# A change to a kernel

A Trainium2 kernel in raw Bass. Each change is traced through the code before it is run; then its result is given, and at the end why.

## The inputs

From the reference program:

~~~python
D_MODEL = 1024
BATCH = 1
SEQ = 256
DEPTH = 2
N_MIXERS = 2
N_META = 16
GDN_HEADS = 8
GDN_HEAD_DIM = 128
GDN_WIDTH = GDN_HEADS * GDN_HEAD_DIM
GDN_CONV = 4
CHUNK = 64
META_PAD = (-N_META) % CHUNK
SC_WIDTH = D_MODEL
SC_CONV = 3
D_FF = 2816
FFN_CONV = 3
N_LAYERS_A = (DEPTH + 1) // 2
N_LAYERS_B = DEPTH // 2
ALPHA = (2.0 * DEPTH) ** 0.25
BETA_INIT = (8.0 * DEPTH) ** -0.25
LN_EPS = 1e-5
RMS_EPS = 1e-6
L2_EPS = 1e-6
Q_BLOCK = 128
P_DIM = 256
MLA_HEADS = 8
MLA_NOPE = 64
MLA_ROPE = 32
MLA_V = 64
Q_LORA = 256
KV_LORA = 256
ROPE_BASE = 10000.0
SB_HEADS = 8
SB_DIM = 64
FOX_HEADS = 16
FOX_DIM = 64
D_FF_2 = ((-(-8 * D_MODEL // 3)) + 255) // 256 * 256
DEEPNORM_ALPHA = (2.0 * DEPTH) ** 0.25
DEEPNORM_BETA = (8.0 * DEPTH) ** -0.25
N_EVEN = (DEPTH + 1) // 2
N_ODD = DEPTH // 2
IN_A = Q_LORA + KV_LORA + MLA_ROPE
IN_B = 3 * SB_HEADS * SB_DIM
IN_C = 3 * FOX_HEADS * FOX_DIM + FOX_HEADS
MIX_A = MLA_HEADS * MLA_V + SB_HEADS * SB_DIM
def setup_inputs(seed=0):
    out = dict(first_inputs(seed))
    for name, value in second_inputs(seed + 1).items():
        if name != "x":
            out[name + "_2"] = value
    return out
def setup_inputs(seed=0):
    import zlib
    import numpy as np
    out = dict(_drawn_inputs(seed))
    spreads = {}
    factors = {'a_norm': 8.0, 'a_q_norm_2': 8.0, 'a_kv_norm_2': 8.0, 'ple_b_gate_2': 8.0}
    for name, (base, spread) in spreads.items():
        noise = np.random.default_rng([zlib.crc32(name.encode()), seed]).standard_normal(out[name].shape)
        drawn = base * np.exp(spread * noise) if base else spread * noise
        out[name] = __import__('jax').numpy.asarray(drawn.astype(out[name].dtype))
    for name, factor in factors.items():
        out[name] = (out[name] * factor).astype(out[name].dtype)
    return out
~~~

## The kernel

This version passes the check below. Parts that the changes do not touch are left out, as marked.

~~~python
from contextlib import ExitStack
import numpy as np
import concourse.bass as bass
from concourse import mybir
F32 = mybir.dt.float32
F32R = mybir.dt.float32r
ALU = mybir.AluOpType
ACT = mybir.ActivationFunctionType
AX = mybir.AxisListType.X
P = 128
D = 1024
KT = D // P
SEQ, META = 256, 16
L = SEQ + META
# ... lines 15 to 29 left out
U = {}
NU = 0
for _n, _c in _SIZES:
    U[_n] = NU
# ... lines 34 to 58 left out
ROWS = ["a_out", "down0", "b_out", "down1", "m_out", "down2", "f_out", "down3"]
ROW_UNITS = [dict(_SIZES)[_n] for _n in ROWS]
ROW_BASE = {}
_at = 0
for _n, _c in zip(ROWS, ROW_UNITS):
# ... lines 64 to 72 left out
LAST_ORDER = [_last_order(n) for n in range(8)]
X_SETS = ["h0", "gdn", "ln0", "ln1", "b", "ln2", "ln3", "x3", "att", "ln4", "ln5", "ple", "fox", "ln6", "ln7"]
X_HI_BEFORE, X_LO_BEFORE = {}, {}
_hi = _lo = 0
for _n in X_SETS:
    X_HI_BEFORE[_n], X_LO_BEFORE[_n] = _hi, _lo
# ... lines 79 to 109 left out
def build(nc, w, wba, h0, par, ca, cb, cs, pin, out):
    with ExitStack() as ctx:
        sems = {}
        def S(name):
            if name not in sems:
                sems[name] = ctx.enter_context(nc.semaphore(name))
            return sems[name]
# ... lines 117 to 122 left out
        both = sb("both", [P, 2 * KT, L])
        r, sq = both[:, 0:KT, :], both[:, KT:2 * KT, :]
        wide_v = both[:, :, :].rearrange("p a n -> p (a n)")[:, 0:4 * D].rearrange("p (i a n) -> p i a n", i=2, n=P)
        x_hi = sb("x_hi", [P, KT, L], F32R)
        x_lo = sb("x_lo", [P, KT, L], F32R)
# ... lines 128 to 150 left out
        def C(name, rows=slice(0, P), n=None):
            n = dict(_CONST_A)[name] if n is None else n
# ... lines 153 to 238 left out
        def q_d(hd, rows=slice(0, P), cols=slice(0, SEQ)):
            if hd < 8:
                return (x_hi if hd < 4 else x_lo)[rows, 4 + hd % 4, cols]
# ... lines 242 to 275 left out
            return misc[b]
        def freed(name):
            return S(f"misc{BANK_USE[name][0]}_free")
        def was_read(eng, name):
            b, n = BANK_USE[name]
            eng.wait_ge(S(f"misc{b}_free"), n + 1)
        def by_block(t):
            return t.rearrange("p a (b c) -> p a b c", c=SUB)
        def block_of(n):
            return C("heads").unsqueeze(1).unsqueeze(3).to_broadcast([P, n, 8, SUB])
        def one_head(base, hd, sign=0):
            at, rows = (0, slice(0, 40)) if base == 0 else (8, slice(64, P))
            return pick[rows, 16 * sign + at + hd:16 * sign + at + hd + 1].to_broadcast([rows.stop - rows.start, P])
        def two_parts(i, base):
            return rows_r[0:40, i, :] if base == 0 else rows_r[64:P, i, :]
        @block.sync
        def _(sp):
            sp.dma_start(ba_raw[:, :, :], wba).then_inc(S("raw0"), 16)
            for c in range(4):
                sp.dma_start(h[:, 2 * c:2 * c + 2, :], h0[:, 2 * c:2 * c + 2, :]).then_inc(S(f"h0_in{c}"), 16)
            for u in range(1, RING):
                sp.dma_start(raw[:, u, :], w[u]).then_inc(S(f"raw{u}"), 16)
                if u == 2:
                    sp.dma_start(prm[:, :], par).then_inc(S("prm_in"), 16)
            n = (NU - RING) // RING
            with sp.Fori(0, n) as i:
                for b in range(RING):
                    sp.wait_ge(S("lo_ready"), i * RING + (b + 1))
                    sp.dma_start(raw[:, b, :], w[bass.ds(i * RING + (RING + b), 1)].rearrange("a p n -> (a p) n")
                                 ).then_inc(S(f"raw{b}"), 16)
            for u in range(RING + n * RING, NU):
                sp.wait_ge(S("lo_ready"), u - RING + 1)
                sp.dma_start(raw[:, u % RING, :], w[u]).then_inc(S(f"raw{u % RING}"), 16)
            for m in range(KT):
                sp.wait_ge(S("ple_h"), KT + m + 1)
                sp.dma_start(out[:, m, :], h[:, m, 0:SEQ]).then_inc(S("stored"), 16)
            sp.wait_ge(S("stored"), 16 * KT)
        def units(eng, u0, n, body):
            pre = RING if u0 < RING < n else 0
            full = (n - pre) // RING
            full = full if full > 1 else 0
            for b in range(pre):
                body(u0 + b, u0 + b, b)
            if full:
                with eng.Fori(0, full) as i:
                    for b in range(RING):
                        body(i * RING + (u0 + pre + b), u0 + pre + b, i * RING + (pre + b))
            for b in range(pre + full * RING, n):
                body(u0 + b, u0 + b, b)
        def at(t, j, cols=slice(None)):
            return t[:, j, cols] if isinstance(j, int) else t[:, bass.ds(j, 1), cols].rearrange("p a n -> p (a n)")
        @block.tensor
        def _(pe):
            def start_unit(u, s, wait_acc=True):
                pe.wait_ge(S("hi_ready"), u + 1)
                if wait_acc and s >= RING:
                    pe.wait_ge(S("acc_used"), u - (RING - 1))
            def three(o, wh, wl, xh, xl, first, last):
                pe.matmul(o, wh, xh, start=first, stop=False)
                pe.matmul(o, wh, xl, start=False, stop=False)
                return pe.matmul(o, wl, xh, start=False, stop=last)
            def rounded(o, wh, xh, xl, first):
                pe.matmul(o, wh, xh, start=first, stop=False)
                pe.matmul(o, wh, xl, start=False, stop=False)
            def panels(u0, n, N, x_set=None, x=(x_hi, x_lo), off=0, narrow=0):
                def columns(s):
                    return slice(off + narrow * ((s - u0) % 2), N)
                def body(u, s, j, x_before=None):
                    slot = s % RING
                    start_unit(u, s)
                    cols = columns(s)
                    o = acc[slot][:, 0:cols.stop - cols.start]
                    for k in range(KT):
                        if x_before is not None:
                            pe.wait_ge(S("x_ready"), x_before + k + 1)
                        rounded(o, w_hi[:, slot, k * P:k * P + P], x[0][:, k, cols], x[1][:, k, cols], k == 0)
                    pe.wait_ge(S("lo_ready"), u + 1)
                    for k in range(KT):
                        mm = pe.matmul(o, w_lo[:, slot, k * P:k * P + P], x[0][:, k, cols], start=False, stop=(k == KT - 1))
                    mm.then_inc(S("unit_done"), 1)
# ... lines 356 to 362 stand in the diff
                    for q, u in enumerate((u0, u0 + 1)):
                        if i == 0:
                            pe.wait_ge(S("lo_ready"), u + 1)
                        pe.matmul(acc[u % RING][:, 0:N - narrow * q], w_lo[:, u % RING, k * P:k * P + P], x[0][:, k, narrow * q:N], start=False, stop=False)
                for i, k in enumerate(order):
                    c = slice(k * P, k * P + P)
                    for q, u in enumerate((u0, u0 + 1)):
                        if i == 0:
                            pe.wait_ge(S("hi_ready"), u + 1)
                            pe.wait_ge(S("acc_used"), released + q if released < u0 else u0)
                            pe.wait_ge(S("x_hi"), hi + 1)
                        elif q == 0:
                            pe.wait_ge(S("x_hi"), hi + i + 1)
                        o = acc[u % RING][:, 0:N - narrow * q]
                        mm = pe.matmul(o, w_hi[:, u % RING, c], x[0][:, k, narrow * q:N], start=(i == 0), stop=False)
                        if i == q == 0 and owed[0]:
                            mm.then_inc(S("unit_done"), 1)
                            owed[0] = 0
                    if i >= 2:
                        remainders(i - 2)
                    if i == 2 and between is not None:
                        variance(*between)
                remainders(KT - 2)
                remainders(KT - 1)
# ... lines 387 to 392 stand in the diff
                            mm.then_inc(S("unit_done"), 1)
            def four_by_tile(u0, N, x_set, x):
                def remainder(u):
                    pe.wait_ge(S("lo_ready"), u + 1)
                    for k in range(KT):
                        mm = pe.matmul(acc[u % RING][:, 0:N], w_lo[:, u % RING, k * P:k * P + P], x[0][:, k, 0:N], start=False, stop=(k == KT - 1))
                    mm.then_inc(S("unit_done"), 1)
                for k in range(KT):
                    pe.wait_ge(S("x_ready"), X_LO_BEFORE[x_set] + k + 1)
                    for u in range(u0, u0 + 3):
                        if k == 0:
                            start_unit(u, u)
                        rounded(acc[u % RING][:, 0:N], w_hi[:, u % RING, k * P:k * P + P], x[0][:, k, 0:N], x[1][:, k, 0:N], k == 0)
                start_unit(u0 + 3, u0 + 3)
                for k in range(KT):
                    rounded(acc[(u0 + 3) % RING][:, 0:N], w_hi[:, (u0 + 3) % RING, k * P:k * P + P], x[0][:, k, 0:N], x[1][:, k, 0:N], k == 0)
                for u in range(u0, u0 + 4):
                    remainder(u)
            def spin(n, o):
                for _ in range(n):
                    pe.matmul(o[:, 0:512], spun[:, :], spun[:, :].unsqueeze(1).to_broadcast([P, 4, P]), start=True, stop=True)
            owed = [0]
            def variance(n, N):
# ... lines 416 to 423 stand in the diff
            def row_stage(n, N, operand):
                u0, nk = U[ROWS[n]], ROW_UNITS[n]
                def parts(u, s, k, m):
                    c = slice(m * P, m * P + P)
                    xh, xl = operand(k, N)
                    return bank[m][:, 0:N], w_hi[:, s % RING, c], w_lo[:, s % RING, c], xh, xl
                def ready(u, k):
                    pe.wait_ge(S("hi_ready"), u + 1)
                    if nk == FT:
                        pe.wait_ge(S("a_ready"), k + (FT * (n // 2) + 3))
                    else:
                        pe.wait_ge(S("x_ready"), k + (X_LO_BEFORE[("gdn", "b", "att", "fox")[n // 2]] + 1))
                def row(u, s, k, banks, first):
                    for m in banks:
                        o, wh, wl, xh, xl = parts(u, s, k, m)
                        rounded(o, wh, xh, xl, first)
                    pe.wait_ge(S("lo_ready"), u + 1)
                    for m in banks:
                        o, wh, wl, xh, xl = parts(u, s, k, m)
                        mm = pe.matmul(o, wl, xh, start=False, stop=False)
                    return mm
                def one(u, s, k):
                    ready(u, k)
                    row(u, s, k, DOWN_ORDER, False).then_inc(S("unit_done"), 1)
                for k in range(3):
                    ready(u0 + k, k)
                    row(u0 + k, u0 + k, k, DOWN_ORDER[:4], k == 0)
                pe.wait_ge(S("o_split"), KT * (n // 2 - 1)) if n in (4, 6) else pe.wait_ge(S("acc_used"), u0)
                for k in range(3):
                    row(u0 + k, u0 + k, k, DOWN_ORDER[4:], k == 0).then_inc(S("unit_done"), 1)
                full = (nk - 7) // RING
                if full:
                    with pe.Fori(0, full) as i:
                        for b in range(RING):
                            one(i * RING + (u0 + 3 + b), u0 + 3 + b, i * RING + (3 + b))
                for k in range(3 + RING * full, nk - 2):
                    one(u0 + k, u0 + k, k)
                ready(u0 + nk - 2, nk - 2)
                ready(u0 + nk - 1, nk - 1)
                pe.wait_ge(S("lo_ready"), u0 + nk)
                for j, m in enumerate(LAST_ORDER[n]):
                    mm = three(*parts(u0 + nk - 2, u0 + nk - 2, nk - 2, m), False, False)
                    if j == KT - 1:
                        mm.then_inc(S("unit_done"), 1)
                    three(*parts(u0 + nk - 1, u0 + nk - 1, nk - 1, m), False, True).then_inc(S("bank_done"), 1)
                owed[0] = 1
            def mixed(k, N):
                return x_hi[:, M_ORDER[k], 0:N], x_lo[:, M_ORDER[k], 0:N]
            def hidden(k, N):
                return at(a_hi, k, slice(0, N)), at(a_lo, k, slice(0, N))
            def tile_of_x(k, N):
                return x_hi[:, k, 0:N], x_lo[:, k, 0:N]
            def tile_of_y(k, N):
                return yb_hi[:, k, 0:N], yb_lo[:, k, 0:N]
            def ups(n, u0, N):
                split_x = (x2[:, :, 0:N], x2[:, :, N:2 * N])
                after_norm(n, u0, N, 2)
                panels(u0 + 2, 2 * RAW_CONV - 2, N + 2, narrow=2)
                pe.wait_ge(S("x2_ready"), KT * (n // 2 + 1))
                panels(u0 + 2 * RAW_CONV, 36 - 2 * RAW_CONV, N, None, split_x, narrow=2)
                mean_of_h(n + 1, N)
                panels(u0 + 36, 2 * FT - 36, N, None, split_x, narrow=2)
                pe.wait_ge(S("hm_set"), n + 2)
            def high_and_low(u0, n):
                def body(u, s, j):
                    slot = s % RING
                    start_unit(u, s)
                    o = acc[slot]
                    for k in range(KT - 1):
                        pe.matmul(o[:, 0:2 * SEQ], w_hi[:, slot, k * P:k * P + P], x2[:, k, 0:2 * SEQ], start=(k == 0), stop=False)
                    pe.wait_ge(S("lo_ready"), u + 1)
                    for k in range(KT):
                        pe.matmul(o[:, 0:SEQ], w_lo[:, slot, k * P:k * P + P], x2[:, k, 0:SEQ], start=False, stop=False)
                    pe.matmul(o[:, 0:2 * SEQ], w_hi[:, slot, D - P:D], x2[:, KT - 1, 0:2 * SEQ], start=False, stop=True).then_inc(S("unit_done"), 1)
                units(pe, u0, n, body)
            def plain_ups(n, u0):
                after_norm(n, u0, SEQ)
                panels(u0 + 2, 2 * RAW_PAIRS - 2, SEQ + 2)
                pe.wait_ge(S("x2_ready"), KT * (n // 2 + 1))
                high_and_low(u0 + 2 * RAW_PAIRS, 36 - 2 * RAW_PAIRS)
# ... lines 504 to 511 left out
            for k in range(KT):
                pe.wait_ge(S("x_hi"), k // 2 + 1)
                pe.matmul(ba, w_hi[:, ba_slot, k * P:k * P + P], x_hi[:, k, 0:L], start=(k == 0), stop=False)
                pe.matmul(ba, w_lo[:, ba_slot, k * P:k * P + P], x_hi[:, k, 0:L], start=False, stop=False)
            for k in range(KT):
                pe.wait_ge(S("x_ready"), 2 * (k // 2) + 2)
                mm = pe.matmul(ba, w_hi[:, ba_slot, k * P:k * P + P], x_lo[:, k, 0:L], start=False, stop=(k == KT - 1))
# ... lines 519 to 785 left out
            def tokens(u0, tiles, xh, xl, banks, part=None):
                n = tiles // 2
                for j in range(n) if part is None else part:
# ... lines 789 to 822 left out
            first_pair(U["m_sbqk"], SEQ, "x3", X3_ORDER, U["m_sbqk"] - 3, y3)
# ... lines 824 to 960 left out
            def ffn_and_ple(i, n, up, dn, proj, gate):
# ... lines 962 to 965 left out
                else:
# ... lines 967 to 971 left out
                    first_pair(gate, SEQ + 2, f"ln{n}", LAST_ORDER[n], dn + 5, between=(n, SEQ))
# ... lines 973 to 996 left out
        def _(act):
# ... lines 998 to 1022 left out
            def layer_norm(n, N):
                u0, nk = U[ROWS[n]], ROW_UNITS[n]
                full = (nk - 8) // RING
                for j in range(2):
                    act.wait_ge(S("unit_done"), u0 + j + 1)
                    if j == 0:
                        g0 = PC[f"ln_b{n}"]
                        A(x_hi[:, :, N:N + 1], prm[:, g0:g0 + 8].unsqueeze(2), ACT.Copy).then_inc(S("b_hi"), 1)
# ... lines 1031 to 1040 left out
                for j, m in enumerate(LAST_ORDER[n]):
# ... lines 1042 to 1045 left out
                    A(x_hi[:, m, 0:N], r[:, m, 0:N], ACT.Copy, scale=par_col(f"ln_g{n}", m)).then_inc(S("x_hi"), 1)
# ... lines 1047 to 1071 left out
            for k in range(4):
                act.wait_ge(S(f"h0_in{k}"), 16)
                A(x_hi[:, 2 * k:2 * k + 2, :], h[:, 2 * k:2 * k + 2, :], ACT.Copy).then_inc(S("x_hi"), 1)
# ... lines 1075 to 1209 left out
            A(x_hi[:, :, PART[0]], r[:, :, PART[0]], ACT.Copy).then_inc(S("x_hi_early"), 1)
            act.wait_ge(S("unit_done"), U["proj0"] + 1)
            split(U["proj0"] + RING, U["proj0"] + RING)
            for i in range(2):
                act.wait_ge(S("o_gated"), i + 2)
                A(x_hi[:, 4 * i:4 * i + 4, PART[1]], r[:, 4 * i:4 * i + 4, PART[1]], ACT.Copy).then_inc(S("x_hi"), 4)
# ... lines 1216 to 1224 left out
            act.wait_ge(S("x_ready"), 2 * KT)
# ... lines 1226 to 1242 left out
            def up_phase(u0, N, conv):
# ... lines 1244 to 1265 left out
                def pair(u, s, j):
# ... lines 1267 to 1272 left out
                    if conv is not None:
# ... lines 1274 to 1283 left out
                    if conv is None:
# ... lines 1285 to 1299 left out
                with act.Fori(0, (18 - first) // 2) as i:
                    for b in range(2):
                        (whole_pair if conv is None else conv_pair)(i * RING + (u0 + 2 * first + 2 * b), u0 + 2 * first + 2 * b, i * 2 + (first + b))
                mean_read(2 * ups[0] + 1, N)
                for j in range(18, FT):
                    if conv is None:
# ... lines 1306 to 1326 left out
            def yb_high(k):
                act.wait_ge(S("b_done"), k + 1)
                A(yb_hi[:, k, 0:N_B], r[:, k, 0:N_B], ACT.Copy).then_inc(S("x_hi"), 1)
# ... lines 1330 to 1349 left out
            def x3_high(k):
# ... lines 1351 to 1356 left out
                a.then_inc(S("x_hi"), 1)
# ... lines 1358 to 1444 left out
            def o_high(m, ob, pvs):
                act.wait_ge(S("pv_done"), pvs)
                A(x_hi[:, ob + m, 0:SEQ], acc[m % 4][:, 0:SEQ], ACT.Copy).then_inc(S("x_hi"), 1)
# ... lines 1448 to 1454 left out
            def mla_high(m):
                act.wait_ge(S("pv_done"), 2 * m + 2)
                A(x_hi[:, m, 0:SEQ], acc[2 + m % 2][:, 0:SEQ], ACT.Copy).then_inc(S("x_hi"), 1)
# ... lines 1458 to 1472 left out
            def sb_high(m):
                act.wait_ge(S("sb_pv"), 2 * m + 2)
                A(x_hi[:, 4 + m, 0:SEQ], acc[m % 2][:, 0:SEQ], ACT.Copy).then_inc(S("x_hi"), 1)
# ... lines 1476 to 1498 left out
            def y_copy(k):
                act.wait_ge(S("ple_h"), k + 1)
                A(yp_hi[:, k, 0:SEQ], h[:, k, 0:SEQ], ACT.Copy).then_inc(S("x_hi"), 1)
# ... lines 1502 to 1593 left out
        def _(dve):
# ... lines 1595 to 1612 left out
            def layer_norm(n, N, off):
                u0, nk = U[ROWS[n]], ROW_UNITS[n]
# ... lines 1615 to 1628 left out
                V.tensor_tensor(x_lo[:, :, N:N + 1], prm[:, g0:g0 + 8].unsqueeze(2), x_hi[:, :, N:N + 1].bitcast(F32), ALU.subtract)
                def low(j):
                    m = LAST_ORDER[n][j]
                    dve.wait_ge(S("x_hi"), x_hi_n[0] + j + 1)
                    V.scalar_tensor_tensor(out=x_lo[:, m, 0:N], in0=r[:, m, 0:N], scalar=par_col(f"ln_g{n}", m), in1=x_hi[:, m, 0:N].bitcast(F32), op0=ALU.mult, op1=ALU.subtract).then_inc(S("x_ready"), 1)
                for j, m in enumerate(LAST_ORDER[n]):
# ... lines 1635 to 1666 left out
            for k in range(0, KT, 2):
                dve.wait_ge(S("x_hi"), k // 2 + 1)
                V.tensor_tensor(x_lo[:, k:k + 2, :], h[:, k:k + 2, :], x_hi[:, k:k + 2, :].bitcast(F32), ALU.subtract).then_inc(S("x_ready"), 2)
# ... lines 1670 to 1923 left out
            V.tensor_tensor(x_lo[:, :, PART[0]], r[:, :, PART[0]], x_hi[:, :, PART[0]].bitcast(F32), ALU.subtract)
# ... lines 1925 to 1928 left out
            for i in range(2):
                x_hi_n[0] += 4
                dve.wait_ge(S("x_hi"), x_hi_n[0])
                V.tensor_tensor(x_lo[:, 4 * i:4 * i + 4, PART[1]], r[:, 4 * i:4 * i + 4, PART[1]], x_hi[:, 4 * i:4 * i + 4, PART[1]].bitcast(F32), ALU.subtract).then_inc(S("x_ready"), 4)
# ... lines 1933 to 1949 left out
            def up_phase(u0, N, conv):
# ... lines 1951 to 1967 left out
                def second_half(gate, u, s, j):
                    times_rstd(gate, u + 1, s + 1, N, 2 if conv is not None else 0).then_inc(S("ffn_tg"), 1)
                    dve.wait_ge(S("ffn_tg"), j + (scaled + 1))
                    dve.sem_inc(S("acc_used"), 1)
                def pair(u, s, j):
                    par = (s - u0) // 2 % 2
                    M = N - 2 if conv is not None else N
# ... lines 1975 to 1978 left out
                    if conv is not None:
# ... lines 1980 to 1996 left out
                if conv is None:
# ... lines 1998 to 2017 left out
            def y_low(k):
                x_hi_n[0] += 1
                dve.wait_ge(S("x_hi"), x_hi_n[0])
                V.tensor_tensor(yb_lo[:, k, 0:N_B], r[:, k, 0:N_B], yb_hi[:, k, 0:N_B].bitcast(F32), ALU.subtract).then_inc(S("x_ready"), 1)
# ... lines 2022 to 2067 left out
            dve.wait_ge(S("x_ready"), X_LO_BEFORE["x3"])
# ... lines 2069 to 2084 left out
            for k in X3_ORDER:
                x_hi_n[0] += 1
                dve.wait_ge(S("x_hi"), x_hi_n[0])
# ... lines 2088 to 2092 left out
                v.then_inc(S("x_ready"), 1)
# ... lines 2094 to 2178 left out
            def o_low(m, ob):
                x_hi_n[0] += 1
                dve.wait_ge(S("x_hi"), x_hi_n[0])
                if m:
                    dve.wait_ge(S("o_split"), KT + m)
                    dve.sem_inc(S("x_ready"), 1)
                V.tensor_tensor(x_lo[:, ob + m, 0:SEQ], acc[m % 4][:, 0:SEQ], x_hi[:, ob + m, 0:SEQ].bitcast(F32), ALU.subtract).then_inc(S("o_split"), 1)
# ... lines 2186 to 2209 left out
            def mixed_low(tile, bank):
                x_hi_n[0] += 1
                dve.wait_ge(S("x_hi"), x_hi_n[0])
                V.tensor_tensor(x_lo[:, tile, 0:SEQ], bank[:, 0:SEQ], x_hi[:, tile, 0:SEQ].bitcast(F32), ALU.subtract).then_inc(S("o_split"), 1)
                mixed_n[0] += 1
                dve.wait_ge(S("o_split"), mixed_n[0])
                dve.sem_inc(S("x_ready"), 1)
# ... lines 2217 to 2253 left out
            def ffn_and_ple(i, n, up, dn, proj, gate):
# ... lines 2255 to 2266 left out
                def low_of(k):
                    if i == 0:
                        dve.wait_ge(S("x_hi"), X_HI_BEFORE["ple"] + k + 1)
                        V.tensor_tensor(yp_lo[:, k, 0:SEQ], h[:, k, 0:SEQ], yp_hi[:, k, 0:SEQ].bitcast(F32), ALU.subtract).then_inc(S("x_ready"), 1)
# ... lines 2271 to 2322 left out
            dve.sem_inc(S("x_ready"), 1)
# ... lines 2324 to 2326 left out
        def _(pool):
            pool.sem_inc(S("a_ready"), 2)
            G = nc.gpsimd
            def squares(n, N):
                order = LAST_ORDER[n]
                for j in range(1, KT):
# ... lines 2333 to 2335 left out
                    G.tensor_tensor(hs[:, 0:N], (sq[:, order[0]] if j == 1 else hs)[:, 0:N], sq[:, order[j], 0:N], ALU.add).then_inc(S("sq_added"), 1)
# ... lines 2337 to 2377 left out
                    G.tensor_tensor(a_lo[:, j, 0:M], av[:, j % 2, 0:M], a_hi[:, j, 0:M].bitcast(F32), ALU.subtract).then_inc(S("a_ready"), 1)
                    if i >= 2:
                        for k in range(2 * j, min(2 * j + 2, KT)):
                            low_half(k)
                    else:
                        for k in range(2) if j == 0 else range(j + 1, min(j + 2, KT)):
                            low_half(k)
                        if j < KT // 2:
                            times(KT // 2 + j)
                    if KT <= j < 2 * KT - 1:
                        add_up(2 * i + 1, j - KT, N)
                for j in range(KT):
                    centre(2 * i + 1, j, N)
            G.memset(w_lo[:, U["ba"] % RING, :].bitcast(F32), 0.0).then_inc(S("ba_lo_zero"), 1)
            G.memset(kqv[:, 8:16, 0:OFF_Q], 0.0).then_inc(S("q_zero"), 1)
            for c in (2, 3):
                pool.wait_ge(S(f"h0_in{c}"), 16)
            pool.wait_ge(S("con_in"), 16)
            pool.wait_ge(S("con_g_in"), 16)
            G.tensor_copy(masks[:, 0, :], C("ident"))
            G.tensor_copy(masks[:, 1, :], C("causal"))
            G.tensor_copy(pick[:, :], C("pick"))
            G.tensor_copy(masks[:, 2, :], C("meta")).then_inc(S("masks_set"), 1)
            for j in range(HEADS_A):
                pool.wait_ge(S("kqv_silu"), j + 1)
                G.tensor_tensor(sq[:, j, :], kqv[:, j, :], kqv[:, j, :], ALU.mult).then_inc(S("k_squared"), 1)
                for a in (2 * j, 2 * j + 1) if j < 4 else ():
                    if a < KT - 1:
                        add_up(0, a, L)
            def pack(i, j0):
                G.tensor_copy(packed[:, i, :].rearrange("p (a n) -> p a n", a=8), kqv[:, j0:j0 + 8, CHUNK[0]]).then_inc(S("packed"), 1)
            pack(0, 0)
            was_read(pool, "ss_k")
            def square_q(j):
                pool.wait_ge(S("kqv_silu"), 8 + j + 1)
                G.tensor_tensor(sq[:, j, :], kqv[:, 8 + j, :], kqv[:, 8 + j, :], ALU.mult).then_inc(S("q_squared"), 1)
            for j in range(3):
                square_q(j)
            for b in range(5):
                ps = slice(4 * b - 3, 4 * b + 1) if b else slice(0, 1)
                was_read(pool, f"kk{b}")
                G.tensor_tensor(by_block(Y[:, ps, :]), by_block(E[:, ps, :]), block_of(ps.stop - ps.start), ALU.mult).then_inc(S("e_masked"), 1)
            square_q(3)
            def z_low(i):
                u = U["z"] + i
                pool.wait_ge(S("hi_ready"), u + 1)
                pool.wait_ge(S("lo_ready"), u)
                G.tensor_tensor(w_lo[:, u % RING, :], raw[:, u % RING, :], w_hi[:, u % RING, :].bitcast(F32), ALU.subtract).then_inc(S("lo_ready"), 1)
            for i in (7, 8):
                z_low(i)
            pool.wait_ge(S("own_inverse"), 1)
            G.tensor_tensor(by_block(Y[:, GROUPS[1], :]), y_own[:, GROUPS[1], :].unsqueeze(2).to_broadcast([P, 6, 8, SUB]), block_of(6), ALU.mult).then_inc(S("y_mid_set"), 1)
            pool.wait_ge(S("y_set"), 2)
            for i in (9, 10):
                z_low(i)
            for j in range(4, HEADS_A):
                square_q(j)
            for j in range(KT):
                centre(0, j, L)
            pool.wait_ge(S("p0_in"), 16)
            G.tensor_copy(p0_hi[:, :, :], p0_raw[:, :, :]).then_inc(S("p0_hi"), 1)
            pool.wait_ge(S("p0_hi"), 1)
            G.tensor_tensor(p0_lo[:, :, :], p0_raw[:, :, :], p0_hi[:, :, :].bitcast(F32), ALU.subtract).then_inc(S("p0_split"), 1)
            pool.wait_ge(S("kqv_silu"), 24)
            squares(0, N_MIX)
            low_parts(0, 0, N_MIX, N_FFN0)
            squares(1, N_FFN0)
            for k in range(KT):
                if k >= 2:
                    pool.wait_ge(S("b_done"), k // 2)
                G.tensor_tensor(h[:, k, 0:N_FFN0], r[:, k, 0:N_FFN0], rstd[:, 0:N_FFN0], ALU.mult).then_inc(S("ln_h1"), 1)
            kept[0] += 1
            pool.wait_ge(S("ln_h"), KT * 2)
            for j in range(KT - 1):
                add_up(2, j, N_FFN0)
            pool.wait_ge(S("b_done"), KT)
            for j in range(KT):
                centre(2, j, N_FFN0)
            pool.wait_ge(S("p_hi"), 1)
            G.tensor_tensor(p_lo[:, :, :], p_raw, p_hi[:, :, :].bitcast(F32), ALU.subtract).then_inc(S("p_split"), 1)
            squares(2, N_B)
            low_parts(1, 2, N_B, N_FFN1)
            squares(3, SEQ)
            for k in range(4, KT):
                G.tensor_tensor(r[:, k, 0:SEQ], r[:, k, 0:SEQ], rstd[:, 0:SEQ], ALU.mult).then_inc(S("ln_times"), 1)
            for k in range(4, KT):
                pool.wait_ge(S("ln_times"), k - 3)
                G.tensor_scalar(h[:, k, 0:SEQ], r[:, k, 0:SEQ], par_col("ln_g3", k), par_col("ln_b3", k), ALU.mult, ALU.add).then_inc(S("ln_h"), 1)
            G.memset(q_sl[:, :, :].bitcast(F32), 0.0).then_inc(S("q_sl_zero"), 1)
            for k in range(4):
                pool.wait_ge(S("ln_scaled"), k + 1)
                G.tensor_scalar(h[:, k, 0:SEQ], r[:, k, 0:SEQ], par_col("ln_b3", k), None, ALU.add).then_inc(S("ln_h"), 1)
            pool.wait_ge(S("ln_h"), KT * 4)
            for j in range(KT - 1):
                add_up(4, j, SEQ)
            pool.wait_ge(S("rope_in"), 2)
            for hd in range(8):
                G.tensor_copy(k_m[64:96, hd, :], rope_t[64:96, 0, :]).then_inc(S("k_rope"), 1)
            pool.wait_ge(S("x_ready"), X_LO_BEFORE["x3"] + KT)
            pool.wait_ge(S("c_sum"), 2)
            pool.wait_ge(S("k_rope"), 8)
            for i in range(2):
                G.memset(wide_v[:, i, :, :], 0.0).then_inc(S("v_zero"), 1)
            pool.wait_ge(S("v_zero"), 2)
            pool.wait_ge(S("o_split"), KT)
            for j in range(KT):
                centre(4, j, SEQ)
            for n in range(2):
                squares(4 + 2 * n, SEQ)
                low_parts(2 + n, 4 + 2 * n, SEQ, SEQ)
                squares(5 + 2 * n, SEQ)
                for k in range(KT):
                    G.tensor_tensor(h[:, k, 0:SEQ], r[:, k, 0:SEQ], rstd[:, 0:SEQ], ALU.mult).then_inc(S("ln_h1"), 1)
                kept[0] += 1
                if n == 0:
                    pool.wait_ge(S("ple_h"), KT)
                    for j in range(KT - 1):
                        add_up(6, j, SEQ)
                    G.memset(dn[:, :].bitcast(F32), 0.0).then_inc(S("fox_zero"), 1)
                    pool.wait_ge(S("fox_zero"), 1)
                    halves = ((0, slice(64, 128)), (1, slice(0, 64)))
                    for odd, half in halves:
                        for a, (tiles, n) in ((0, (x_hi[half, 4 + odd:8:2, 0:SEQ], 2)), (4, (x_lo[half, 4 + odd:8:2, 0:SEQ], 2)), (8, (q_late[half, odd:8:2, :], 4))):
                            G.tensor_copy(tiles, CBv("sel", half)[:, a + odd:a + 2 * n:2].unsqueeze(2).to_broadcast([64, n, SEQ])).then_inc(S("sel_set"), 1)
                    pool.wait_ge(S("sel_set"), 6)
                    pool.wait_ge(S("dn_ready"), 1)
                    for odd, half in halves:
                        if odd:
                            pool.wait_ge(S("dn_spread"), 1)
                        G.tensor_copy(k_fl[half, odd:16:2, :], dn[0:64, :].bitcast(F32).unsqueeze(1).to_broadcast([64, 8, SEQ])).then_inc(S("dn_spread"), 1)
                    pool.wait_ge(S("dn_spread"), 2)
                    for i in range(2):
                        G.memset(wide_v[:, i, :, :], 0.0).then_inc(S("v_zero"), 1)
                    pool.wait_ge(S("dn_spread"), 2)
                    pool.wait_ge(S("x_ready"), X_LO_BEFORE["ple"] + KT)
                    for j in range(KT):
                        centre(6, j, SEQ)
def _constants():
    p, f = np.arange(P)[:, None], np.arange(P)[None, :]
    a = np.zeros((P, NCA), np.float32)
    def put(into, cols, name, value):
        into[:, cols[name]:cols[name] + value.shape[1]] = value
    full = f
    put(a, CA, "ident", np.eye(P))
    put(a, CA, "ones", np.ones((P, P)))
    put(a, CA, "spread", (p % 32 == f // META) * 1.0)
    put(a, CA, "heads", (p // META == np.arange(8)[None, :]) * 1.0)
    put(a, CA, "groups", (p // 32 == np.arange(4)[None, :]) * 1.0)
    put(a, CA, "causal", np.where(f >= p, 0.0, NEG))
    put(a, CA, "meta", np.where((f >= p) & (f // META == p // META), 0.0, NEG))
    levels = [(p // (2 * s) == f // (2 * s)) & (p // s % 2 == 1) & (f // s % 2 == 0) for s in (16, 32, 64)]
    put(a, CA, "levels", np.concatenate(levels, 1) * 1.0)
    put(a, CA, "own", (p % SUB == np.arange(SUB)[None, :]) * 1.0)
    eight = np.arange(8)[None, :]
    pick = np.concatenate([(p == eight) | (p == 32 + eight), (p == 64 + eight) | (p == 96 + eight)], 1) * 1.0
    put(a, CA, "pick", np.concatenate([pick, -pick], 1))
    rows = np.stack([f // SUB * SUB + j == p for j in range(SUB - 1)], 1).astype(np.float32)
    put(a, CA, "one_col", np.repeat(np.arange(15)[None, :] == 7, P, 0) * 1.0)
    b = np.zeros((P, NCB), np.float32)
    zero = np.zeros((P, P))
    blocks = np.where(p // 64 >= full // 64, 0.0, NEG)
    put(b, CB, "mla_mask", np.concatenate([blocks, zero, blocks], 1))
    causal = np.where(p >= full, 0.0, NEG)
    put(b, CB, "fox_mask", np.concatenate([causal, zero, causal], 1))
    past = np.where(p < full, 0.0, NEG)
    put(b, CB, "sb_mask", past)
# ... lines 2544 to 2671 left out
~~~

## The check

Each version is built for the chip and then run in the instruction-level simulator with its race detector on. The run must end, and the outputs must be finite and agree with the reference within bounds. A version can fail by a data race, a semaphore race, a deadlock, NaN or inf, wrong values, a read of memory that it has not written, or a refusal by the build. The simulator fills memory that was never written with NaN and refuses most reads of bytes that still belong to an earlier tile.

## Change 1, to the kernel above

~~~diff
--- before.py
+++ after.py
@@ -356,7 +356,7 @@
                 if x_set is not None:
                     body(u0, u0, 0, X_LO_BEFORE[x_set])
                 units(pe, u0 + (x_set is not None), n - (x_set is not None), body)
-            def first_pair(u0, N, x_set, order, released, x=(x_hi, x_lo), between=None, narrow=0):
+            def first_pair(u0, N, x_set, order, released, x=(x_hi, x_lo), between=None, within=None, narrow=0):
                 hi, lo = X_HI_BEFORE[x_set], X_LO_BEFORE[x_set]
                 def remainders(i):
                     k = order[i]
@@ -387,6 +387,8 @@
                 for i, k in enumerate(order):
                     pe.wait_ge(S("x_ready"), lo + i + 1)
                     c = slice(k * P, k * P + P)
+                    if i == 4 and within is not None:
+                        variance(*within)
                     for q, u in enumerate((u0, u0 + 1)):
                         mm = pe.matmul(acc[u % RING][:, 0:N - narrow * q], w_hi[:, u % RING, c], x[1][:, k, narrow * q:N], start=False, stop=(i == KT - 1))
                         if i == KT - 1:
@@ -416,8 +418,7 @@
                 pe.wait_ge(S("sq_sum"), n + 1)
                 pe.matmul(misc[0][:, 0:N], C("ones"), hs[:, 0:N], start=True, stop=True).then_inc(S("ln_var"), 1)
             def after_norm(n, u0, N, narrow=0):
-                first_pair(u0, N + 2, f"ln{n}", LAST_ORDER[n], U[ROWS[n]] + 1, narrow=narrow)
-                variance(n, N)
+                first_pair(u0, N + 2, f"ln{n}", LAST_ORDER[n], U[ROWS[n]] + 1, within=(n, N), narrow=narrow)
             def mean_of_h(c, N):
                 pe.wait_ge(S("h_sum"), c + 1)
                 pe.matmul(misc[3][:, 0:N], C("ones"), hs[:, 0:N], start=True, stop=True).then_inc(S("h_mean"), 1)
~~~

### Trace

1. The hunks, in order.
   - `first_pair` gains a keyword `within=None` ahead of `narrow`.
   - In the last loop of `first_pair`, which streams `x[1]`, `variance(*within)` is issued at `i == 4`, after the wait on `x_ready` and before that tile's two matmuls.
   - `after_norm` passes `within=(n, N)` and drops the trailing `variance(n, N)`. Touched: `misc[0]`, `hs`, semaphores `sq_sum`, `ln_var`, `x_ready`, `unit_done`.

2. Do any callers break on the signature? The printed ones, `first_pair(U["m_sbqk"], SEQ, "x3", X3_ORDER, U["m_sbqk"] - 3, y3)` and `first_pair(gate, ..., dn + 5, between=(n, SEQ))`, use at most six positional arguments, so `x` is still sixth. `within` stays None there, so those calls emit what they did before.

3. What does `variance` do? It waits `sq_sum >= n + 1`, then runs a matmul of `C("ones")` by `hs[:, 0:N]` into `misc[0]`, `start=True, stop=True`, incrementing `ln_var`. Its first lines are partly outside the hunk; `owed` is declared just before it, and the `between` caller runs it inside `first_pair` at `i == 2` of the high loop. Its operands are on-chip and of the same shape as before.

4. Does the `start=True` clear bits of the open groups? The groups of `u0` and `u0 + 1` sit in `acc[u % RING]`, and the variance target is `misc[0]`. The Trainium skill's page on PSUM says a first matmul clears only the bank holding its output on the written quadrants. In the `between` call the same `misc[0]` matmul stands between accumulating matmuls of the same `acc` banks, so those are distinct banks. The definition of `misc` and `acc` is left out.

5. Can the new wait deadlock? PE at `i == 4` has met `x_ready >= lo + 5`, then waits for `sq_sum >= n + 1`. Before the change it waited there only after all eight x_lo tiles. So the question: does any producer of `sq_sum` need something PE emits after that point? PE emits after it only `unit_done` for `u0` and `u0 + 1` (at `i == KT - 1`) and later work.

6. The producers: Pool `squares` runs j from 1 to 7, adding `sq[:, order[j]]` into `hs` and incrementing `sq_added`. The `sq` tiles come from ACT or DVE in `layer_norm`, whose middle lines are left out. `sq_sum` presumably follows the last addition. In the old order, variance came directly after the `unit_done` increments, so something might wait on those before producing squares. ACT `layer_norm` waits `unit_done >= u0 + j + 1`, with u0 = `U[ROWS[n]]`: these are the row units, not the after-norm pair. The row stage leaves one increment owed, and `first_pair` pays it at `i == q == 0` of the high loop, before the new point.

7. Does the gate call supply evidence? There variance runs at `i == 2` of the high loop, before any `x_ready` wait and before the pair's `unit_done`. It is for the same kind of norm with the same `squares(n, N)` on Pool, odd n. For even n (0, 2, 4, 6) the Pool sequence is `squares(n, ...)` then `low_parts(...)`; squares does not follow the feed-forward. So Pool cannot be waiting on the pair's result before its squares finish.

8. DVE: `low(j)` raises `x_ready` per tile. Could DVE block on `ln_var` before emitting lows 0 to 4? PE only needs `lo + 5` first; before it needed `lo + 8` before variance. So the demand is weaker, and the old order already showed all eight lows come without `ln_var`.

9. Does an earlier `ln_var` let a consumer race? Consumers wait `ln_var` and then read `misc[0]`, rewriting `rstd`. Previously `ln_var` also implied the pair had finished and all eight `x_ready` waits were met. A consumer using that implication might overwrite x_lo, r or the `acc` banks. `rstd` is consumed by `times_rstd` for later units and by Pool's `G.tensor_tensor(h..., r..., rstd...)`; the latter reads r and writes h, while `low` reads r on DVE itself. `low_parts` on Pool may rewrite things after the norm; its lines are left out. The gate path issues `ln_var` still earlier, with the same `layer_norm` code on both engines, and for it x_lo is yet unread.

10. Is `misc[0]` free earlier? The start lines of `variance` carry whatever waits it had, and those moved with it. The row stage's output, if in `misc[0]`, is read before x_hi, which is derived from r, and PE has already waited `x_hi` for all eight tiles.

11. `unit_done` count: if `variance` pays `owed`, it is already 0 at `i == q == 0` of the first loop. Two increments at `i == KT - 1` follow in order, unchanged. `hs` is next rewritten by Pool `add_up`, gated by later `ln_h`, which follows `ln_var`.

12. Weighing. The riskiest new access is the earlier `misc[0]` write while `acc` groups are open and PE waits on `sq_sum`. It is closed by `if i == 2 and between is not None:` with `variance(*between)`, an even earlier position with the same producers. No fault follows from the printed lines; the forecast is a pass, with residual doubt in the unseen layer_norm bodies.

Verdict before the run: it passes the check (chance of passing: 83 in 100).

### Result

The version failed with a data race.

~~~text
RaceCondition: Single-core race (core 0)
WRITE(both) without proper synchronization with prior op READ(both) which is DVE instruction #807, but this WRITE is only synchronized with DVE instructions through #805.
Prior Instruction I-14070 : DVE TensorScalarPtr wait:S[x_hi]>=51 out=[dt.float32r@x_lo_set+1632:[[2176, 128], [1, 256]]] in=[dt.float32@both_set+1632:[[4352, 128], [1, 256]], dt.float32@prm_set+306:[[404, 128], [1, 1]], dt.float32@x_hi_set+1632:[[2176, 128], [1, 256]]] op0=AluOpType.mult reverse0=False op1=AluOpType.subtract reverse1=False apply_transpose=False is_tensor_scalar_addr=False is_scalar_tensor_tensor=True is_tensor_tensor_scan=False negate_second_output=False  update:S[x_ready]++1
Current Instruction I-15975 :  PL TensorTensor out=[dt.float32@both_set+1632:[[4352, 128], [1, 256]]] in=[dt.float32@both_set+1632:[[4352, 128], [1, 256]], dt.float32@rstd_set:[[272, 128], [1, 256]]] op=AluOpType.mult  update:S[ln_times]++1
~~~

## Why change 1 failed

Another version passed the same check. Against the failing version:

~~~diff
--- before.py
+++ after.py
@@ -2459,6 +2459,7 @@
             squares(2, N_B)
             low_parts(1, 2, N_B, N_FFN1)
             squares(3, SEQ)
+            pool.wait_ge(S("x_ready"), X_LO_BEFORE["ln3"] + KT)
             for k in range(4, KT):
                 G.tensor_tensor(r[:, k, 0:SEQ], r[:, k, 0:SEQ], rstd[:, 0:SEQ], ALU.mult).then_inc(S("ln_times"), 1)
             for k in range(4, KT):
~~~

The message names a write-after-read pair on `both`, whose first half is `r`. The DVE `low(j)` of norm 3 reads `in0=r[:, m, 0:N]` (#807). Pool's `G.tensor_tensor(r[:, k, 0:SEQ], r[:, k, 0:SEQ], rstd[:, 0:SEQ], ALU.mult).then_inc(S("ln_times"), 1)` rewrites it in place. Offset 1632 is 6·272, so both touch tile 6, columns 0 to 255.

Before the change, `variance(n, N)` followed the whole pair in `after_norm` (the call for norm 3 is among the lines left out). Its `ln_var` therefore came after PE's wait `lo + i + 1` with i = 7, that is, after all eight lows. Whatever Pool waits on for `rstd` (that line is left out, but `rstd` needs the variance) carried that order. Now `variance(*within)` stands at `i == 4`, after the wait for only five lows. Pool's synchronization reaches DVE #805, and #807, a later low, is uncovered.

The repair puts `pool.wait_ge(S("x_ready"), X_LO_BEFORE["ln3"] + KT)` ahead of the in-place loop. That count is reached only after all eight lows, so it is a real cure. The deciding rule is the message's; the Trainium skill's architecture overview adds that engines run in parallel and synchronize only through semaphores. On a chip nothing printed holds Pool behind that read, so `x_lo` can take scaled values; the corruption itself is not run.

The trace in hindsight. Step 9 went wrong. It asked the right question, that a consumer relying on `ln_var` "might overwrite x_lo, r or the `acc` banks", then closed it with "Pool's `G.tensor_tensor(h..., r..., rstd...)`; the latter reads r and writes h". That holds for norms 1, 5 and 7, but after `squares(3, SEQ)` the printed loop `for k in range(4, KT)` writes `r` itself. The "same `layer_norm` code" was taken as evidence from the gate path without checking that its norm writes `r` in Pool. The printed Pool code for the later norms writes `h` there.

Comparing the five lows met at `i == 4` with tiles 4 to 7 rewritten by Pool would have raised the doubt: three lows are still open there. Which tiles they hold depends on `LAST_ORDER`, built by `_last_order`, whose definition is left out; the message shows that tile 6 is one of them. Step 8 looked only at progress; "the demand is weaker" is true for deadlock and is exactly the lost ordering. Step 12 consequently ranked the `misc[0]` write as riskiest. Step 7 holds, but only against deadlock: it asks what `squares` waits for, not what Pool writes after it.

To carry over. When a signalling matmul is moved ahead of waits on the same engine, list what its semaphore used to imply through those waits, and check every downstream in-place write, norm by norm, against reads that were ordered only that way.
